# A change to a kernel

A Trainium2 kernel in Tile. Each change is traced through the code before it is run; then its result is given, and at the end why.

## The inputs

From the reference program:

~~~python
D_MODEL = 1024
BATCH = 1
SEQ = 512
DEPTH = 2
N_EVEN = (DEPTH + 1) // 2
N_ODD = DEPTH // 2
RMS_EPS = 1e-6
MLA_HEADS = 8
MLA_NOPE = 64
MLA_ROPE = 32
MLA_V = 64
Q_LORA = 384
KV_LORA = 256
ROPE_BASE = 10000.0
Q_BLOCK = 128
MLA_OUT = MLA_HEADS * MLA_V
MLA_COLS = Q_LORA + KV_LORA + MLA_ROPE
RWKV_HEAD = 64
RWKV_DIM = D_MODEL // 2
RWKV_HEADS = RWKV_DIM // RWKV_HEAD
DECAY_LORA = 64
AAA_LORA = 64
GATE_LORA = 128
RWKV_GN_EPS = RWKV_HEAD * 1e-5
RWKV_COLS = 3 * RWKV_DIM + DECAY_LORA + AAA_LORA + GATE_LORA
IN_EVEN = MLA_COLS + RWKV_COLS
MIX_EVEN = MLA_OUT + RWKV_DIM
HG_K = 128
HG_HEADS = D_MODEL // HG_K
HG_V = D_MODEL // HG_HEADS
HG_QK_DIM = HG_HEADS * HG_K
HG_V_DIM = HG_HEADS * HG_V
HG_CHUNK = 32
IN_ODD = 2 * HG_QK_DIM + 2 * HG_V_DIM
FFN_HIDDEN = -(-8 * D_MODEL // (3 * 256)) * 256
kernel_name = 'hybrid_mla_rwkv7_hgrn2_adaln'
_first_inputs = setup_inputs
~~~

The reference program's inputs, by name, type and shape:

~~~text
x: float32 [1, 512, 1024]
c: float32 [1, 1024]
positions: int32 [1, 512]
ada_w: float32 [2, 1024, 6144]
ada_b: float32 [2, 6144]
norm_mix: float32 [2, 1024]
norm_ffn: float32 [2, 1024]
w_in_even: float32 [1, 1024, 2464]
mla_q_norm: float32 [1, 384]
mla_w_uq: float32 [1, 384, 768]
mla_kv_norm: float32 [1, 256]
mla_w_ukv: float32 [1, 256, 1024]
rwkv_mu: float32 [1, 1792]
rwkv_w0: float32 [1, 512]
rwkv_w2: float32 [1, 64, 512]
rwkv_a0: float32 [1, 512]
rwkv_a2: float32 [1, 64, 512]
rwkv_g2: float32 [1, 128, 512]
rwkv_k_k: float32 [1, 512]
rwkv_k_a: float32 [1, 512]
rwkv_r_k: float32 [1, 8, 64]
rwkv_ln_w: float32 [1, 512]
rwkv_ln_b: float32 [1, 512]
w_out_even: float32 [1, 1024, 1024]
w_in_odd: float32 [1, 1024, 4096]
hg_lb_logits: float32 [2, 1024]
hg_out_norm: float32 [1, 128]
w_out_odd: float32 [1, 1024, 1024]
ffn_w_gate: float32 [2, 1024, 2816]
ffn_w_up: float32 [2, 1024, 2816]
ffn_w_down: float32 [2, 2816, 1024]
final_norm: float32 [1024]
~~~

## The kernel

This version passes the check below. Parts that the changes do not touch are left out, as marked.

~~~python
from contextlib import ExitStack
from itertools import cycle
import numpy as np
import concourse.bass as bass
import concourse.tile as tile
from concourse import mybir
F32 = mybir.dt.float32
F32R = mybir.dt.float32r
I32 = mybir.dt.int32
NX = 2
MJ, MK = 2, 1
HEAD_OUT = (1, 2, 2, 3)
ADA_A = [1, 2, 1, 0]
ADA_H = [1, 3, 2, 2, 5, 2, 1, 4]
BF16 = mybir.dt.bfloat16
U8 = mybir.dt.uint8
AF = mybir.ActivationFunctionType
ALU = mybir.AluOpType
AX = mybir.AxisListType
PSUM = bass.MemoryType.PSUM
P = 128
T = 512
D = 1024
KT = 8
NB = 4
HID = 2816
HT = 22
C_DEC = float(np.exp(-0.5))
EPS = 1e-6
SCALE = 96.0 ** -0.5
NEG = -1.0e30
TWO_PI = 6.283185307179586
PI2_A = 6.28125
MAGIC = 12582912.0
def _cut(v, bits):
    m, e = np.frexp(v)
    return float(np.ldexp(np.floor(m * 2.0 ** bits), e - bits))
PI2_B = _cut(TWO_PI - PI2_A, 11)
PI2_C = float(np.float32(TWO_PI - PI2_A - PI2_B))
INV_FREQ = np.array([
    1.0, 0.5623413324356079, 0.3162277638912201, 0.17782793939113617, 0.10000000149011612,
    0.05623412877321243, 0.03162277862429619, 0.017782794311642647, 0.009999999776482582,
    0.005623413249850273, 0.003162277862429619, 0.0017782794311642647, 0.0010000000474974513,
    0.000562341301701963, 0.0003162277862429619, 0.00017782794020604342], np.float32)
class Cols:
    def __init__(self):
        self.at, self.n = {}, 0
    def add(self, name, n):
        self.at[name] = (self.n, n)
        self.n += n
PRM = Cols()
for _n, _k in (("ada_b", 96), ("norm_mix", 16), ("norm_ffn", 16), ("final_norm", 8),
               ("q_norm", 3), ("kv_norm", 2), ("mu", 14), ("w0", 4), ("a0", 4), ("k_k", 4),
               ("k_a", 4), ("r_k", 4), ("ln_b", 4), ("ln_w", 4), ("lb", 16), ("out_norm", 1)):
    PRM.add(_n, _k)
CST = Cols()
for _n, _k in (("ident", 128), ("cent", 128), ("BB", 128), ("B2", 2), ("invf", 1), ("phase", 1)):
    CST.add(_n, _k)
MSK = Cols()
for _n, _k in (("rw", 256), ("hg", 80), ("diag", 32)):
    MSK.add(_n, _k)
def _const_arrays():
    c = np.zeros((P, CST.n), np.float32)
    m = np.zeros((P, MSK.n), np.float32)
    i = np.arange(P)
    def put(a, cols, name, v):
        o, n = cols.at[name]
        a[:, o:o + n] = v
    put(c, CST, "ident", np.eye(P))
    causal = np.where(np.arange(T)[None] <= i[:, None] + 3 * P, 0.0, NEG).astype(np.float32)
    put(c, CST, "BB", i[:, None] // 64 == i[None] // 64)
    put(c, CST, "cent", np.eye(P) - (i[:, None] // 64 == i[None] // 64) / 64.0)
    e = (i[:64, None] % 32 == i[None] % 32).astype(np.float32)
    put(c, CST, "B2", np.stack([i < 64, i >= 64], 1))
    f = np.concatenate([INV_FREQ, INV_FREQ, -INV_FREQ, INV_FREQ])
    put(c, CST, "invf", np.concatenate([f, f])[:, None])
    ph = np.concatenate([np.full(32, np.pi / 2), np.zeros(32)])
    put(c, CST, "phase", np.concatenate([ph, ph])[:, None])
    s, t = i[:, None] % 64, i[None] % 64
    even = np.where(i[None] < 64, s <= t, s < t)
    odd = np.where(i[None] < 64, s < t, s <= t)
    put(m, MSK, "rw", np.concatenate([even, odd], 1))
    s = i[:, None]
    lv = []
    s, j = s % 32, np.arange(32)
    for b in (1, 2, 4, 8, 16):
        tr = j[(j // b) % 2 == 1][None]
        lv.append((s // b + 1 == tr // b) & ((s // b) % 2 == 0))
    put(m, MSK, "hg", np.concatenate(lv, 1))
    put(m, MSK, "diag", s == j[None])
    return c, m, e, causal
def _build(tc, I, out, dbg=None):
    nc = tc.nc
    with ExitStack() as ctx:
        _body(ctx, tc, nc, I, out, dbg or {})
def _body(ctx, tc, nc, I, out, dbg):
    V, S_, G, TE = nc.vector, nc.scalar, nc.gpsimd, nc.tensor
    cnt = [0]
    def nm(s):
        cnt[0] += 1
        return f"{s}_{cnt[0]}"
    def pools(stack, *specs, space=None):
        def make(bufs, n=T, dt=F32):
            tag = nm("p")
            kw = {"space": space} if space else {}
            pool = stack.enter_context(tc.tile_pool(name=tag, bufs=bufs, **kw))
            return lambda d=None: pool.tile([P, n], d or dt, tag=tag, name=nm("t"))
        return [make(*sp) if isinstance(sp, tuple) else make(sp) for sp in specs]
    cp = ctx.enter_context(tc.tile_pool(name="cp", bufs=1))
    WR, WH, WL = pools(ctx, (2, 1024), (2, 1024, F32R), (2, 1024, F32R))
    tp = ctx.enter_context(tc.tile_pool(name="tp", bufs=8))
    X_, = pools(ctx, 8)
    TB = {1: 4, 2: 4, 4: 8, 8: 6}
    def t_(n, dt=F32, own=""):
        return tp.tile([P, n], dt, tag=f"t{n}{own}", name=nm("t"), bufs=4 if own else TB[n])
    def dump(name, ap):
        if name in dbg:
            nc.sync.dma_start(out=dbg[name], in_=ap)
    def load(pool, name, n, dt=F32):
        t = pool.tile([P, n], dt, name="c_" + name)
        nc.sync.dma_start(out=t, in_=I[name])
        return t
    cond = cp.tile([P, D], F32, name="cond")
    nc.sync.dma_start(out=cond[0:1], in_=I["c"])
    xT = [X_() for _ in range(KT)]
    for k in range(KT):
        nc.sync.dma_start(out=xT[k], in_=I["xT"][k])
    prm = load(cp, "prm", PRM.n)
    cst = cp.tile([P, CST.n], F32, name="cst")
    nc.sync.dma_start(out=cst[:, :P], in_=I["cst"][:, :P])
    ones, means = cp.tile([P, 1], F32, name="ones"), cp.tile([P, 2], F32, name="means")
# ... lines 132 to 134 left out
    msk = cp.tile([P, MSK.n], U8, name="msk")
    def pr(name, j=0, n=1):
        o, _ = PRM.at[name]
        return prm[:, o + j:o + j + n]
    def cs_(name):
        o, n = CST.at[name]
        return cst[:, o:o + n]
    def mk(name, j=0, n=None):
        o, w = MSK.at[name]
        return msk[:, o + j:o + j + (n or w)]
    ident = cs_("ident")
    blk = lambda b: slice(b * P, (b + 1) * P)
    c4 = lambda t: t.rearrange("p (c t) -> p c t", c=4)
    c8 = lambda t: t.rearrange("p (c t) -> p c t", c=8)
    def split(raw, hi, lo, n=T):
        S_.copy(hi[:, :n], raw[:, :n])
        V.tensor_tensor(out=lo[:, :n], in0=raw[:, :n], in1=hi[:, :n].bitcast(F32), op=ALU.subtract)
    wsets, wnext = [(WR, WH, WL)], [0]
    def wload(ap, n, keep=False):
        wnext[0] += 1
        R, H, L = wsets[wnext[0] % len(wsets)]
        raw = R()
        nc.sync.dma_start(out=raw[:, :n], in_=ap)
        hi, lo = H(), L()
        split(raw, hi, lo, n)
        return (hi, lo, raw) if keep else (hi, lo)
    def mm3(ps, w, offs, xs, first=True, last=True):
        n = len(offs)
        hi, lo = w
        for q, o in enumerate(offs):
            xh, xl = xs[q]
            a, b = hi[:, o:o + P], lo[:, o:o + P]
            TE.matmul(ps, a, xh, start=first and q == 0, stop=False)
            TE.matmul(ps, b, xh, start=False, stop=False)
            TE.matmul(ps, a, xl, start=False, stop=last and q == n - 1)
    OFF = [k * P for k in range(KT)]
    early = []
    def dense(PA, ap, xs):
        w = early.pop(0) if early else wload(ap, len(xs) * P)
        ps = PA()
        mm3(ps, w, OFF[:len(xs)], xs)
        return ps
    def rsqrt(src, n, mul, add, cap=None, own=""):
        v = t_(n, own=own)
        V.tensor_scalar(out=v, in0=src, scalar1=mul, scalar2=add, op0=ALU.mult, op1=ALU.add)
        y = t_(n, I32, own)
        V.tensor_scalar(out=y, in0=v.bitcast(I32), scalar1=-0.5, scalar2=float(0x5F3759DF), op0=ALU.mult, op1=ALU.add)
        y = y.bitcast(F32)
        a = t_(n, own=own)
        V.scalar_tensor_tensor(out=a, in0=y, scalar=-0.5, in1=y, op0=ALU.mult, op1=ALU.mult)
        V.tensor_tensor(out=a, in0=a, in1=v, op=ALU.mult)
        z = t_(n, own=own)
        V.scalar_tensor_tensor(out=z, in0=a, scalar=1.5, in1=y, op0=ALU.add, op1=ALU.mult)
        V.tensor_tensor(out=a, in0=z, in1=z, op=ALU.mult)
        V.tensor_tensor(out=a, in0=a, in1=v, op=ALU.mult)
        V.scalar_tensor_tensor(out=v, in0=a, scalar=-10.0 / 3.0, in1=a, op0=ALU.add, op1=ALU.mult)
        V.tensor_scalar(out=v, in0=v, scalar1=0.375, scalar2=1.875, op0=ALU.mult, op1=ALU.add)
        y = t_(n, own=own)
        V.tensor_tensor(out=y, in0=z, in1=v, op=ALU.mult)
# ... lines 194 to 196 left out
    def transpose4(ps, src):
        for b in range(NB):
            TE.transpose(ps[:, blk(b)], src[:, blk(b)], ident)
    class Stats:
        def __init__(self, n, alloc):
            self.n, self.alloc, self.acc, self.last = n, alloc, None, None
        def close(self):
            V.tensor_tensor(out=self.acc, in0=self.acc, in1=self.last, op=ALU.add)
            self.last = None
        def add(self, x):
            if self.acc is None:
                self.acc = self.last
            elif self.last is not None:
                V.tensor_tensor(out=self.acc, in0=self.acc, in1=self.last, op=ALU.add)
            self.last = self.alloc()
            S_.activation(self.last, x, AF.Square)
        def end(self, PB):
            ps = PB()
            ts = [t for t in (self.acc, self.last) if t is not None]
            for t in ts:
                for b in range(NB):
                    TE.matmul(ps[:, b:b + 1], t[:, blk(b)], ones, start=t is ts[0] and b == 0,
                              stop=t is ts[-1] and b == NB - 1)
            return rsqrt(ps[:, :NB], NB, 1.0 / self.n, EPS)
    def token_bc(y, PB):
        ps = PB()
        for b in range(NB):
            TE.matmul(ps[:, blk(b)], y[:, b:b + 1].to_broadcast([P, P]), ident, start=b == 0, stop=b == NB - 1)
        return ps
    S_.activation(cond[0:1], cond[0:1], AF.Silu)
    half_b = cp.tile([P, 96], F32, name="half_b")
    V.tensor_single_scalar(out=half_b, in_=pr("ada_b", 0, 96), scalar=0.5, op=ALU.mult)
    mods = [cp.tile([P, 48], F32, name=f"mod{l}") for l in range(2)]
    gA = [[cp.tile([P, KT], F32, name=f"gA{l}{s}") for s in range(2)] for l in range(2)]
    def ada(l, j, alloc):
# ... lines 232 to 241 left out
        if q == 1:
            S_.activation(mod, a[:, 0:1], AF.Identity, bias=pr("ada_b", i))
        else:
            S_.activation(a, a, AF.Identity, bias=half_b[:, i:i + 1], accum_out=mod)
        for s, name, o in ((0, "norm_mix", 8), (1, "norm_ffn", 32)):
# ... lines 247 to 249 left out
    def mod_tile(l, s, k, rb, M_, H_):
        sh = 24 * s + k
        u = M_()
        V.scalar_tensor_tensor(out=u, in0=xT[k], scalar=gA[l][s][:, k:k + 1], in1=rb, op0=ALU.mult, op1=ALU.mult)
        b = mods[l][:, sh:sh + 1]
        hi, lo = H_(), H_()
        S_.activation(hi, u, AF.Identity, bias=b)
        V.scalar_tensor_tensor(out=lo, in0=u, scalar=b, in1=hi.bitcast(F32), op0=ALU.add, op1=ALU.subtract)
        return hi, lo
    def norm_h(l, s, y, M_, H_, PB):
        rb = token_bc(y, PB)
        return [mod_tile(l, s, k, rb, M_, H_) for k in range(KT)]
    def residual(ps, k, gate, stats):
        V.scalar_tensor_tensor(out=xT[k], in0=ps, scalar=gate, in1=xT[k], op0=ALU.mult, op1=ALU.add)
        if stats:
            stats.add(xT[k])
    def ahead(l, s, ap, nxt, xg, ps, bp, rb):
        hi, lo, raw = wload(ap, D, keep=True)
        for k in range(KT):
            mm3(ps, (hi, lo), [k * P], [xg[k]], first=k == 0, last=k == KT - 1)
# ... lines 270 to 272 left out
        b = t_(1, own="b")
        S_.copy(b, bp[:, 0:1])
        early.extend(wload(n, D) for n in nxt)
        def end():
            w = WR()
            t, rbs = w[:, :T], w[:, T:]
            S_.copy(rbs, rb)
            V.tensor_tensor(out=t, in0=ps, in1=rbs, op=ALU.mult)
            return t, b, rbs
        return end
    def scaled(l, s, k, alloc):
        g = gA[l][s][:, k:k + 1]
        hi, lo = alloc(), alloc()
        S_.activation(hi, xT[k], AF.Copy, scale=g)
        V.scalar_tensor_tensor(out=lo, in0=xT[k], scalar=g, in1=hi.bitcast(F32), op0=ALU.mult, op1=ALU.subtract)
        return hi, lo
    def ffn(l, rb, first, extra=(), nxt=None):
        with ExitStack() as st:
            M_, A_, AD = pools(st, 8, (22, T, F32R), (2, 1024))
            PA = lambda: next(banks)()
            todo = list(extra)
            due = [0.0]
            def more(n):
                due[0] += n
                while todo and due[0] >= 1:
                    due[0] -= 1
                    ada(*todo.pop(0), AD)
# ... lines 300 to 304 left out
            for half in range(2):
                acts = []
                for j in range(half * nh, half * nh + nh):
                    sg = M_()
                    if j == 0:
                        S_.activation(sg, first[0], AF.Silu, bias=first[1])
                    else:
                        S_.activation(sg, dense(PA, I[f"fg{l}"][j], hs), AF.Silu)
                    V.tensor_tensor(out=sg, in0=dense(PA, I[f"fu{l}"][j], hs), in1=sg, op=ALU.mult)
                    hi, lo = A_(), A_()
                    split(sg, hi, lo)
                    acts.append((hi, lo))
                    more(MJ)
                for k in range(KT):
# ... lines 319 to 323 left out
                    if half and nxt is not None:
                        xg.append(scaled(l + 1, 0, k, H_))
                    more(MK)
            rb = token_bc(stats.end(PB), PB)
            return rb, ahead(l + 1, 0, nxt[0], nxt[1:], xg, PA(), PB(), rb) if nxt is not None else None
    later = iter(range(16, 40))
    def gates(n, alloc):
        for _ in range(n):
            ada(0, next(later), alloc)
    with ExitStack() as l0:
        AB, RP, M_ = pools(l0, (1, 8 * 1024), 21, 20)
        HR = lambda: M_(F32R)
        lp = l0.enter_context(tc.tile_pool(name="lp", bufs=1))
        yh = [None] * KT
        pairs = [None] * 4
        e_all = lp.tile([P, 32], F32, name="e_all")
        bv = [lp.tile([P, T], F32, name=f"bv{p}") for p in range(4)]
        causal = lp.tile([P, T], BF16, name="causal")
        trig = lp.tile([P, T], F32, name="trig")
        onesr = trig[0:1, :P]
        V.memset(onesr, 1.0)
        with ExitStack() as st:
            PC, = pools(st, 2, space=PSUM)
            for q in range(2):
                ps, cq = PC(), cond[:, q * T:(q + 1) * T]
                TE.matmul(ps, onesr, cq[0:1], start=True, stop=True)
                (V.tensor_copy if q else S_.copy)(cq, ps)
        A_all = AB()
        A5 = A_all.rearrange("p (e g w q f) -> p e g w q f", e=2, g=4, w=2, q=4)
        A4 = [A5[:, :, c // 2, c % 2] for c in range(8)]
        chunk = lambda t, c: t[c // 4][:, (c // 2 % 2) * 256 + (c % 2) * P:(c // 2 % 2) * 256 + (c % 2) * P + P]
        SCA, = pools(l0, (1, 1024))
        with ExitStack() as ph:
            RT, = pools(ph, 9)
            pp = ph.enter_context(tc.tile_pool(name="pp", bufs=1))
            omu = pp.tile([P, 14], F32, name="omu")
            V.tensor_scalar(out=omu, in0=pr("mu", 0, 14), scalar1=-1.0, scalar2=1.0, op0=ALU.mult, op1=ALU.add)
            oka = pp.tile([P, 4], F32, name="oka")
            V.tensor_scalar(out=oka, in0=pr("k_a", 0, 4), scalar1=-1.0, scalar2=1.0, op0=ALU.mult, op1=ALU.add)
            G.memset(A_all, 0.0)
            rst = pp.tile([P, T], F32, name="rst")
            G.memset(rst, 1.0)
            G.memset(c8(rst)[:, :, 0:1], 0.0)
            def shifted(j, ps, alloc):
                o = alloc()
                S_.activation(o, ps, AF.Copy, scale=omu[:, j:j + 1])
                V.scalar_tensor_tensor(out=o[:, 1:], in0=ps[:, :T - 1], scalar=pr("mu", j), in1=o[:, 1:],
                                       op0=ALU.mult, op1=ALU.add)
                return o
            hs = []
            with ExitStack() as st:
                PA, PP = pools(st, 6, 2, space=PSUM)
# ... lines 376 to 381 left out
                for k in range(KT):
                    ada(0, 8 + k, RP)
                    ada(0, k, RP)
                    hs.append(mod_tile(0, 0, k, rb, M_, HR))
                    w = wload(I["win0a"][k], 768)
                    for j in range(6):
                        mm3(ps6[j], w, [j * P], [hs[k]], first=k == 0, last=k == KT - 1)
                pre = {j: shifted(j, ps6[j], RT if j == 0 else RP if j in (1, 4) else X_) for j in (5, 4, 0, 2, 3, 1)}
            PS, PT, PO = pools(l0, 2, 1, 1, space=PSUM)
            PP, PA1, PA2 = pools(ph, 1, 1, 2, space=PSUM)
            banks = cycle((PA2, PA2, PA1))
            PA = lambda: next(banks)()
# ... lines 394 to 404 left out
            def rw_prep(p, d, wa):
                k, r, v = d["k"], d["r"], d["v"]
                zw = PT()
                TE.matmul(zw, w2a2[0:64, blk(p)], wa[0:64], start=True, stop=True)
                sw = RT()
                S_.activation(sw, zw, AF.Sigmoid, bias=pr("w0", p))
                za = PO()
                TE.matmul(za, w2a2[64:128, blk(p)], wa[64:128], start=True, stop=True)
                a = RT()
                S_.activation(a, za, AF.Sigmoid, bias=pr("a0", p))
# ... lines 415 to 440 left out
                k2 = cs
                V.tensor_scalar(out=k2, in0=a, scalar1=pr("k_a", p), scalar2=oka[:, p:p + 1],
                                op0=ALU.mult, op1=ALU.add)
                V.tensor_tensor(out=k2, in0=k2, in1=k, op=ALU.mult)
                rk = k
                V.scalar_tensor_tensor(out=rk, in0=r, scalar=pr("r_k", p), in1=k2, op0=ALU.mult, op1=ALU.mult)
                yield
                bp = PP()
                TE.matmul(bp, cs_("BB"), rk, start=True, stop=True)
                V.tensor_tensor(out=bv[p], in0=bp, in1=v, op=ALU.mult)
                S_.activation(bv[p], bv[p], AF.Identity, bias=pr("ln_b", p))
                ar, bk = [RP(), RP()], [RP(), RP()]
                g2v = lambda t, q: t[:, 256 * q:256 * q + 256].rearrange("p (g t) -> p g t", g=2)
                g4v = lambda t, q: t[:, 256 * q:256 * q + 256].rearrange("p (g w t) -> p g w t", g=2, w=2)
                inner = lambda t: t.rearrange("p (g x) -> p g x", g=2)[:, :, 64:192]
                inner4 = lambda t: t.rearrange("p (g w t) -> p g w t", g=2, w=4)[:, :, 1:3, :]
                outer = lambda t: t.rearrange("p (g w t) -> p g w t", g=2, w=4)[:, :, 0:4:3, :]
                for q in range(2):
                    V.tensor_tensor(out=inner(ar[q])[:, :, 1:], in0=g2v(kk, q)[:, :, 1:],
                                    in1=g2v(pw, q)[:, :, :P - 1], op=ALU.mult)
                    V.tensor_tensor(out=inner4(ar[q])[:, :, :, 0:1], in0=g4v(kk, q)[:, :, :, 0:1],
                                    in1=pm[:, 4 * q:4 * q + 4].rearrange("p (g w) -> p g w", g=2).unsqueeze(3),
                                    op=ALU.mult)
                    V.tensor_tensor(out=outer(ar[q]), in0=g4v(r, q), in1=g4v(pw, q), op=ALU.mult)
                V.scalar_tensor_tensor(out=kk, in0=kk, scalar=-1.0, in1=a, op0=ALU.mult, op1=ALU.mult)
                for q in range(2):
                    V.tensor_tensor(out=inner(bk[q]), in0=g2v(kk, q), in1=g2v(pi, q), op=ALU.mult)
                    V.tensor_tensor(out=outer(bk[q]), in0=g4v(k2, q), in1=g4v(pi, q), op=ALU.mult)
                pairs[p] = dict(ar=ar, bk=bk, v=v)
            sc = SCA()
            sc5 = sc.rearrange("p (j g h) -> p g h j", j=32, g=4)
            def a_mats(p):
                for hp in range(2):
                    rows = slice(64 * hp, 64 * hp + 64)
                    for w in range(2):
                        ps = (PT, PO)[w]()
                        for g in range(4):
                            c = 2 * g + w
                            TE.matmul(ps[:, blk(g)], chunk(pairs[p]["bk"], c)[rows], chunk(pairs[p]["ar"], c)[rows],
                                      start=g == 0, stop=g == 3)
                        dst = A5[:, hp, :, w, p]
                        V.copy_predicated(dst, mk("rw", P * w, P).unsqueeze(1).to_broadcast([P, 4, P]), c4(ps))
                        o = 64 - 64 * w
                        for b in range(2):
                            rr = slice(o + 32 * b, o + 32 * b + 32)
                            S_.copy(sc5[rr, :, 4 * hp + p], dst[rr, :, o + 32 * b:o + 32 * b + 32])
            proj = lambda j, alloc: pre[j] if j < 6 else shifted(j, dense(PA, I["win0"][j - 6], hs), alloc)
            wa = proj(0, RT)
            S_.activation(wa[0:64], wa[0:64], AF.Tanh)
            todo = iter(())
            for p in range(4):
                d = {}
                d["k"] = proj(2 + 3 * p, X_)
                next(todo, None)
                d["r"] = proj(3 + 3 * p, X_)
                for _ in todo:
                    pass
                if p:
                    a_mats(p - 1)
                d["v"] = proj(4 + 3 * p, RP)
                if p == 0:
                    sg = proj(1, RP)
                    S_.activation(sg, sg, AF.Sigmoid)
                todo = rw_prep(p, d, wa)
                next(todo)
                gates(ADA_A[p], RP)
            for _ in todo:
                pass
            a_mats(3)
        with ExitStack() as ph:
            RM, = pools(ph, 4)
            Rm = []
            with ExitStack() as st:
                SC, GS = pools(st, (2, 1024), (2, 256))
                tmp_, = pools(st, (2, 1024))
                PG, = pools(st, 2, space=PSUM)
                u, f = SC(), SC()
                V.transpose(u, sc)
                G.memset(f, 0.0)
                G.memset(f[:, 0:1024:33], 1.0)
                def at(t, row, col, *dims):
                    return bass.AP(tensor=t.tensor, offset=t.offset + 32 * row + col,
                                   ap=[list(t.ap[0])] + [list(d) for d in dims])
                for s in range(15):
                    n, m = 15 - s, s + 1
                    d = tmp_()[:, :2 * n * m].rearrange("p (b t m) -> p b t m", b=2, t=n)
                    V.tensor_tensor(out=d, in0=at(u, s + 1, s, (528, 2), (32, n), (0, m)),
                                    in1=at(f, s, 0, (528, 2), (0, n), (1, m)), op=ALU.mult)
                    rows = at(f, s + 1, 0, (528, 2), (32, n), (1, m))
                    V.tensor_tensor(out=rows, in0=rows, in1=d, op=ALU.add)
                y = tmp_()[:, :256].rearrange("p (t m) -> p t m", t=16)
                for m in range(0, 16, 4):
                    n = 16 - m
                    d = tmp_()[:, :64 * n].rearrange("p (t m s) -> p t m s", t=16, m=4)
                    V.tensor_tensor(out=d, in0=at(u, 16, m, (32, 16), (0, 4), (1, n)),
                                    in1=at(f, m, m, (0, 16), (1, 4), (32, n)), op=ALU.mult)
                    V.tensor_reduce(out=y[:, :, m:m + 4], in_=d, axis=AX.X, op=ALU.add)
                ya = y[:, 0:1, 0:1]
                for t in range(0, 16, 4):
                    n = t + 4
                    d = tmp_()[:, :64 * n].rearrange("p (t m s) -> p t m s", t=4, m=16)
                    V.tensor_tensor(out=d, in0=at(f, 16 + t, 16, (32, 4), (0, 16), (1, n)),
                                    in1=at(ya, 0, 0, (0, 4), (1, 16), (16, n)), op=ALU.mult)
                    V.tensor_reduce(out=at(f, 16 + t, 0, (32, 4), (1, 16)), in_=d, axis=AX.X, op=ALU.add)
                rc, tn = SCA(), SC()
                V.transpose(tn, f.rearrange("p (t m) -> p m t", t=32))
                V.transpose(rc, f)
                blocks = lambda t, g: t.rearrange("p (j g h) -> p g h j", j=32, g=4)[:, g]
                for g in range(4):
                    gp = PG()
                    for w in range(2):
                        o = 64 - 64 * w
                        for h in range(8):
                            TE.matmul(gp[o + 32:o + 64, h * 32:h * 32 + 32],
                                      A4[2 * g + w][o:o + 32, h // 4, h % 4, o + 32:o + 64],
                                      blocks(tn, g)[o:o + 32, h], start=True, stop=True,
                                      tile_position=(o, o + 32))
                    gs = GS()
                    for o in (0, 64):
                        S_.copy(gs[o + 32:o + 64], gp[o + 32:o + 64, :256])
                    wp_ = PG()
                    for o in (0, 64):
                        for h in range(8):
                            TE.matmul(wp_[o:o + 32, h * 32:h * 32 + 32], gs[o + 32:o + 64, h * 32:h * 32 + 32],
                                      blocks(rc, g)[o + 32:o + 64, h], start=True, stop=True,
                                      tile_position=(o + 32, o))
                    r = RM()
                    G.memset(r, 0.0)
                    r3 = r.rearrange("p (h t) -> p h t", h=8)
                    for o in (0, 64):
                        S_.copy(r3[o:o + 32, :, 0:32], blocks(rc, g)[o:o + 32])
                        S_.copy(r3[o + 32:o + 64, :, 32:64], blocks(rc, g)[o + 32:o + 64])
                        V.tensor_copy(r3[o:o + 32, :, 32:64],
                                      wp_[o:o + 32, :256].rearrange("p (h t) -> p h t", h=8))
                    Rm.append(r3)
            with ExitStack() as st:
                XS, YS, YN, UV, BN, SN = pools(st, 1, 2, 1, 3, 2, (2, 256))
                PX, PU, PT_ = pools(st, 2, 1, 1, space=PSUM)
                sb = SCA()
                G.memset(sb, 0.0)
                sbd = [sb[:, 512 * i:512 * i + 512] for i in range(2)]
                bd = lambda t, q: t.rearrange("p (q v) -> p q v", q=4)[64 * q:64 * q + 64, :, 64 * q:64 * q + 64]
                for p in range(4):
                    yh[4 + p] = (RP(F32R), RP(F32R))
                def natural(g):
                    ps = PT_()
                    for p in range(4):
                        TE.matmul(ps[:, blk(p)], pairs[p]["v"][:, blk(g)], cs_("cent"), start=p == 0, stop=p == 3)
                    ev, od = UV(), UV()
                    S_.copy(ev[0:64], ps[0:64])
                    S_.copy(od[64:128], ps[64:128])
                    G.memset(ev[64:128], 0.0)
                    G.memset(od[0:64], 0.0)
                    return ev, od
                h64 = lambda h: slice(64 * h, 64 * h + 64)
                e3 = e_all.rearrange("p (q c) -> p q c", q=4)
                state = [None]
                def chain(c, uv, bn):
                    w = c % 2
                    o, yo = (0, 64) if w else (64, 0)
                    orow = slice(o, o + 64)
                    ps = PX()
                    if c:
                        for p in range(4):
                            TE.matmul(ps[:, blk(p)], chunk(pairs[p]["ar"], c), sbd[c % 2][:, blk(p)],
                                      start=p == 0, stop=False)
                    for h in range(8):
                        TE.matmul(ps[orow, h64(h)], A4[c][:, h % 2, h // 2, orow], uv[:, h64(h)],
                                  start=c == 0 and h == 0, stop=h == 7, tile_position=(0, o))
                    xs = XS()
                    S_.copy(xs[orow], ps[orow])
                    ups = PU()
                    for h in range(8):
                        TE.matmul(ups[orow, h64(h)], Rm[c // 2][orow, (h % 2) * 4 + h // 2], xs[orow, h64(h)],
                                  start=h == 0, stop=h == 7, tile_position=(o, o))
                    V.tensor_copy(uv[orow], ups[orow])
                    if c < 7:
                        sps = PU()
                        for h in range(8):
                            TE.matmul(sps[64 * (h % 2):64 * (h % 2) + 64, h64(h // 2)], bn[:, h64(h)], uv[:, h64(h)],
                                      start=h < 2, stop=h >= 6, tile_position=(0, 64 * (h % 2)))
                        ec = e3[:, :, c:c + 1].to_broadcast([P, 4, 64])
                        q4 = lambda t: t.rearrange("p (q v) -> p q v", q=4)
                        new = sbd[(c + 1) % 2]
                        t = sps[:, :256]
# ... lines 626 to 628 left out
                        for q in range(2):
                            rows = slice(64 * q, 64 * q + 64)
                            V.tensor_tensor(out=bd(new, q), in0=q4(t)[rows], in1=ec[rows], op=ALU.mult)
                        if c < 6:
                            state[0] = SN()
                            V.tensor_tensor(out=q4(state[0]), in0=q4(t), in1=ec, op=ALU.mult)
                    return ps, yo
                def finish(c, uv, xy, yo, ys):
                    yrow = slice(yo, yo + 64)
                    for h in range(8):
                        TE.matmul(xy[yrow, h64(h)], A4[c][:, h % 2, h // 2, yrow], uv[:, h64(h)],
                                  start=c == 0 and h == 0, stop=h == 7, tile_position=(0, yo))
                    S_.copy(ys[yrow], xy[yrow])
                def group_norm(g, ys):
                    b8 = lambda t: t.unsqueeze(2).to_broadcast([P, 8, 64])
                    sq = YN()
                    S_.activation(sq, ys, AF.Square)
                    var = t_(8)
                    V.tensor_reduce(out=var, in_=c8(sq), axis=AX.X, op=ALU.add)
                    rs = rsqrt(var, 8, 1.0 / 64, 64e-5)
                    V.tensor_tensor(out=c8(ys), in0=c8(ys), in1=b8(rs), op=ALU.mult)
                    ps = PT_()
                    transpose4(ps, ys)
# ... lines 652 to 659 left out
                    for p in range(4):
                        hi, lo = yh[4 + p]
                        S_.copy(hi[:, blk(g)], yf[:, blk(p)])
                        V.tensor_tensor(out=lo[:, blk(g)], in0=yf[:, blk(p)], in1=hi[:, blk(g)].bitcast(F32),
                                        op=ALU.subtract)
                def keys(c):
                    ps = PT_()
                    for p in range(4):
                        TE.transpose(ps[:, blk(p)], chunk(pairs[p]["bk"], c), ident)
                    bn = BN()
                    S_.copy(bn, ps)
                    return bn
                nat = {}
                bns = {}
                done = None
                for c in range(8):
# ... lines 676 to 678 left out
                    uv = nat[c // 2][c % 2]
                    bn = keys(c) if c < 7 else None
                    xy, yo = chain(c, uv, bn)
                    if done:
# ... lines 683 to 691 left out
        V.tensor_scalar(out=ang, in0=ang, scalar1=cs_("invf"), scalar2=None, op0=ALU.mult)
        n = pos.bitcast(F32)
        def reduce(turn, consts):
            V.tensor_scalar(out=n, in0=ang, scalar1=1.0 / turn, scalar2=MAGIC, op0=ALU.mult, op1=ALU.add)
            V.tensor_scalar(out=n, in0=n, scalar1=-MAGIC, scalar2=None, op0=ALU.add)
            for c in consts:
                V.scalar_tensor_tensor(out=ang, in0=n, scalar=-c, in1=ang, op0=ALU.mult, op1=ALU.add)
        reduce(TWO_PI * 4096.0, [c * 4096.0 for c in (PI2_A, PI2_B, PI2_C)])
        reduce(TWO_PI, (PI2_A, PI2_B, PI2_C))
        V.tensor_scalar(out=ang, in0=ang, scalar1=cs_("phase"), scalar2=None, op0=ALU.add)
        reduce(TWO_PI, (TWO_PI,))
        V.tensor_scalar(out=ang, in0=ang, scalar1=3.1415925, scalar2=-3.1415925, op0=ALU.min, op1=ALU.max)
# ... lines 704 to 706 left out
        sums = PO()
        for j in range(5):
            ps = dense(PS, I["winl"][j], hs)
            gain = pr("kv_norm", j) if j < 2 else pr("q_norm", j - 2)
            hi, lo = (HR(), HR()) if j < 2 else (X_(F32R), X_(F32R))
            S_.activation(hi, ps, AF.Copy, scale=gain)
            V.scalar_tensor_tensor(out=lo, in0=ps, scalar=gain, in1=hi.bitcast(F32), op0=ALU.mult, op1=ALU.subtract)
            lat.append((hi, lo))
            sq = X_()
            S_.activation(sq, ps, AF.Square)
            if j in (0, 2):
                acc = sq
            else:
                V.tensor_tensor(out=acc, in0=acc, in1=sq, op=ALU.add)
            if j in (1, 4):
# ... lines 722 to 726 left out
        ps = dense(PS, I["winl"][5], hs)
        kr = M_()
        S_.copy(kr[0:64], ps[0:64])
        rkq = lp.tile([P, 12], F32, name="rkq")
        rs = rsqrt(sums[:, :8], 8, 1.0, EPS, own="l")
        V.tensor_copy(rkq[:, :8], rs)
        V.tensor_single_scalar(out=rkq[:, 8:12], in_=rs[:, 4:8], scalar=-SCALE, op=ALU.mult)
        V.tensor_tensor(out=kr[0:64], in0=kr[0:64], in1=trig[0:64], op=ALU.mult)
        kr4, em = PS(), M_()
        nc.sync.dma_start(out=em[0:64, :P], in_=I["E"])
        TE.matmul(kr4, em[0:64, :P], kr[0:64], start=True, stop=True)
        kT = [M_(), M_()]
        for q in range(2):
            rope = slice(64, 128) if q == 0 else slice(0, 64)
            S_.copy(kT[q][rope], kr4[rope])
        wv = wload(I["wv"], 1024)
        vn = [M_() for _ in range(NB)]
        for b in range(NB):
            ps = PS()
            for k in range(2):
                (ch, cl), cols = ckv[k], slice(k * T, (k + 1) * T)
                TE.matmul(ps, ch[:, blk(b)], wv[0][:, cols], start=k == 0, stop=False)
                TE.matmul(ps, ch[:, blk(b)], wv[1][:, cols], start=False, stop=False)
                TE.matmul(ps, cl[:, blk(b)], wv[0][:, cols], start=False, stop=k == 1)
            S_.activation(vn[b], ps, AF.Copy, scale=rkq[:, b:b + 1])
        rbk = M_()
        V.tensor_copy(c4(rbk), rkq[:, 0:4].unsqueeze(2).to_broadcast([P, NB, P]))
        ps = PO()
        transpose4(ps, rbk)
        S_.copy(rbk, ps)
        halves = [(slice(64 * q, 64 * q + 64), slice(64 - 64 * q, 128 - 64 * q)) for q in range(2)]
        mla = {}
        o_pairs = []
        def scores(h, i):
            par = h % 2
            nope, rope = halves[par]
            if i == 0 and par == 0:
# ... lines 764 to 766 left out
                for q in range(2):
                    V.tensor_tensor(out=kT[q][halves[q][0]], in0=kps[halves[q][0]], in1=rbk[halves[q][0]], op=ALU.mult)
                o_pairs.append(X_())
            if i == 0:
                qps = PS()
                mm3(qps, mla["w"], [par * 384 + k * P for k in range(3)], cq)
                qt = M_()
                S_.copy(qt[nope], qps[nope])
                V.tensor_tensor(out=qt[rope], in0=qps[rope], in1=trig[rope], op=ALU.mult)
                mla["q"], mla["sum", h] = qt, t_(4)
            nk = (i + 1) * P
            sps = PS()
            TE.matmul(sps[:, :nk], mla["q"][:, blk(i)], kT[par][:, :nk], start=True, stop=True)
            mn = t_(1)
            V.tensor_tensor_reduce(out=sps[:, :nk], in0=sps[:, :nk], in1=causal[:, 3 * P - i * P:], scale=rkq[:, 8 + i:9 + i],
# ... lines 782 to 786 left out
        def values(h, i, pt):
# ... lines 788 to 794 left out
            pT = M_()
            S_.copy(pT[:, :nk], tps[:, :nk])
            for j in range(i + 1):
                TE.matmul(ops[:, i * 64:(i + 1) * 64], pT[:, blk(j)], vn[j][:, h * 64:(h + 1) * 64],
                          start=j == 0, stop=j == i)
            if i == NB - 1:
                rc = t_(4)
                V.reciprocal(rc, mla["sum", h])
                V.tensor_tensor(out=o_pairs[h // 2].rearrange("p (b w v) -> p b w v", b=NB, w=2)[:, :, h % 2, :],
                                in0=ops[:, :256].rearrange("p (b v) -> p b v", b=NB),
                                in1=rc.unsqueeze(2).to_broadcast([P, NB, 64]), op=ALU.mult)
                if h % 2:
                    ps = PT()
                    transpose4(ps, o_pairs[h // 2])
                    hi, lo = HR(), HR()
                    S_.copy(hi, ps)
                    V.tensor_tensor(out=lo, in0=ps, in1=hi.bitcast(F32), op=ALU.subtract)
                    yh[h // 2] = (hi, lo)
                if h < 4:
                    gates(ADA_H[h], WR)
        PR, = pools(l0, 4, space=PSUM)
        xs = []
        def out_rwkv(n):
            for _ in range(n):
                k = len(xs)
                x = RP()
                nc.sync.dma_start(out=x, in_=I["xT"][k])
                ps = dense(PR, I["wo0"][k, :, T:], yh[4:])
                V.scalar_tensor_tensor(out=x, in0=ps, scalar=mods[0][:, 16 + k:17 + k], in1=x,
                                       op0=ALU.mult, op1=ALU.add)
                xs.append(x)
        before = None
        for h in range(8):
# ... lines 828 to 838 left out
        for k in range(KT):
# ... lines 840 to 843 left out
            stats.add(xT[k])
            xg.append(scaled(0, 1, k, HR if k < 6 else lambda: RP(F32R)))
        rb = token_bc(stats.end(PO), PO)
        first = ahead(0, 1, I["fg0"][0], [], xg, PR(), PT(), rb)()
    for k in range(KT):
        dump(f"x1_{k}", xT[k])
    wsets.append(pools(ctx, (2, 1024), (2, 1024, F32R), (2, 1024, F32R)))
    H_, = pools(ctx, (16, T, F32R))
    PA, PB, PC, PD = pools(ctx, 3, 2, 2, 1, space=PSUM)
    banks = cycle((PA, PC, PA, PC, PA, PD))
    rb, first = ffn(0, first[2], lambda: first, [(0, j) for j in range(40, 48)] + [(1, j) for j in range(48)],
                    [I["win1"][j] for j in range(1 + NX)])
    with ExitStack() as l1:
        M_, R_, C_, Z_, N_, D_, O_ = pools(l1, 8, 10, 8, (4, 256), (2, P), (2, P), (16, T, F32R))
        lp = l1.enter_context(tc.tile_pool(name="lp1", bufs=1))
        lb, olb = lp.tile([P, 8], F32, name="lb"), lp.tile([P, 8], F32, name="olb")
        l0_, l1_ = pr("lb", 0, 8), pr("lb", 8, 8)
        mx, e0, e1 = t_(8), t_(8), t_(8)
        V.tensor_tensor(out=mx, in0=l0_, in1=l1_, op=ALU.max)
        V.tensor_tensor(out=e0, in0=l0_, in1=mx, op=ALU.subtract)
        V.tensor_tensor(out=e1, in0=l1_, in1=mx, op=ALU.subtract)
        S_.activation(e0, e0, AF.Exp)
        S_.activation(e1, e1, AF.Exp)
        V.tensor_tensor(out=mx, in0=e0, in1=e1, op=ALU.add)
        V.reciprocal(mx, mx)
        V.tensor_tensor(out=e0, in0=e0, in1=mx, op=ALU.mult)
        V.tensor_tensor(out=e1, in0=e1, in1=mx, op=ALU.mult)
        V.tensor_tensor(out=e1, in0=e0, in1=e1, op=ALU.add)
        V.tensor_tensor(out=lb, in0=e1, in1=e0, op=ALU.subtract)
        V.tensor_scalar(out=olb, in0=lb, scalar1=-1.0, scalar2=1.0, op0=ALU.mult, op1=ALU.add)
# ... lines 874 to 876 left out
        def hg_head(h):
            w1 = lambda j: I["win1"][4 * h + j]
            f = R_()
            if h == 0:
                S_.activation(f, first[0], AF.Sigmoid, bias=first[1])
            else:
                S_.activation(f, dense(PA, w1(0), hs), AF.Sigmoid)
            V.tensor_scalar(out=f, in0=f, scalar1=olb[:, h:h + 1], scalar2=lb[:, h:h + 1],
# ... lines 885 to 889 left out
            vt = R_()
            S_.copy(vt, dense(PA, w1(2), hs))
            gt = R_()
            S_.activation(gt, dense(PA, w1(3), hs), AF.Silu)
            return h, f, kk, q, vt, gt
        def hg_mix(h, f, kk, q, vt, gt):
            at, ad = C_(), D_()
            G.memset(at, 0.0)
            G.memset(ad, 0.0)
            dps = PB()
            for c in range(NB):
                for w in range(0, P, 32):
                    sl = slice(c * P + w, c * P + w + 32)
                    TE.matmul(dps[w:w + 32, c * 32:c * 32 + 32], kk[:, sl], q[:, sl], start=True, stop=True,
                              tile_position=(0, w))
            V.copy_predicated(c4(ad), mk("diag").unsqueeze(1).to_broadcast([P, NB, 32]), c4(dps[:, :P]))
            V.tensor_tensor(out=q, in0=q, in1=f, op=ALU.mult)
            vn_ = C_()
            ps = PC()
            transpose4(ps, vt)
            S_.copy(vn_, ps)
            tot, nt = f, T
            for lv in range(7):
                b = 1 << lv
                half = lambda t, w: t.rearrange("p (n w b) -> p n w b", w=2, b=b)[:, :, w, :]
                lps = PB()
                if b < 32:
                    for c in range(NB):
                        for w in range(0, P, 32):
                            sl = slice(c * P + w, c * P + w + 32)
                            TE.matmul(lps[w:w + 32, c * 16:c * 16 + 16], kk[:, sl], half(q[:, sl], 1),
                                      start=True, stop=True, tile_position=(0, w))
                    V.copy_predicated(ad.rearrange("p (c n w b) -> p c n w b", c=4, w=2, b=b)[:, :, :, 1, :],
                                      mk("hg", 16 * lv, 16).rearrange("p (n b) -> p n b", b=b)
                                      .unsqueeze(1).to_broadcast([P, NB, 16 // b, b]),
                                      lps[:, :64].rearrange("p (c n b) -> p c n b", c=4, b=b))
                    if b == 16:
                        for w in range(0, P, 32):
                            S_.copy(c4(at)[w:w + 32, :, w:w + 32], c4(ad)[w:w + 32])
                else:
                    for w in range(0, P, 2 * b):
                        for c in range(NB):
                            o = c * P + w
                            TE.matmul(lps[w:w + b, c * b:(c + 1) * b], kk[:, o:o + b], q[:, o + b:o + 2 * b],
                                      start=True, stop=True, tile_position=(0, w))
                        S_.copy(c4(at)[w:w + b, :, w + b:w + 2 * b],
                                lps[w:w + b, :4 * b].rearrange("p (c t) -> p c t", c=4))
                n2 = nt // 2
                tv = tot[:, :nt].rearrange("p (n w) -> p n w", w=2)
                bc = lambda w: tv[:, :, w:w + 1].to_broadcast([P, n2, b])
                V.tensor_tensor(out=half(q, 1), in0=half(q, 1), in1=bc(0), op=ALU.mult)
                V.tensor_tensor(out=half(kk, 0), in0=half(kk, 0), in1=bc(1), op=ALU.mult)
# ... lines 942 to 946 left out
            transpose4(ps, kk)
            S_.copy(kn, ps)
            ops = PD()
            S = None
            for c in range(NB):
                sl = blk(c)
                TE.matmul(ops[:, sl], at[:, sl], vn_[:, sl], start=True, stop=c == 0)
                if c:
                    TE.matmul(ops[:, sl], q[:, sl], S, start=False, stop=True)
                if c < NB - 1:
# ... lines 957 to 964 left out
                    S = n
# ... lines 966 to 989 left out
    with ExitStack() as st:
        M_, = pools(st, 12)
# ... lines 992 to 995 left out
def _tiles(w, cols=None):
    k, n = w.shape
    return w.reshape(k // P, P, n // P, P).transpose(2, 1, 0, 3).reshape(n // P, P, k)
# ... lines 999 to 1022 left out
        rr = [r, r[:, swap]]
# ... lines 1024 to 1048 left out
def kernel(**inputs):
# ... lines 1050 to 1053 left out
    I = {k: nc.dram_tensor(f"in_{k}", v.shape, mybir.dt.from_np(v.dtype), kind="ExternalInput").ap()
         for k, v in arrays.items()}
    out = nc.dram_tensor("out_0", (KT, P, T), F32, kind="ExternalOutput").ap()
# ... lines 1057 to 1062 left out
~~~

## The check

Each version is built for the chip and then run in the instruction-level simulator with its race detector on. The run must end, and the outputs must be finite and agree with the reference within bounds. A version can fail by a data race, a semaphore race, a deadlock, NaN or inf, wrong values, a read of memory that it has not written, or a refusal by the build. The simulator fills memory that was never written with NaN and refuses most reads of bytes that still belong to an earlier tile. Tile gives a tile its slot at its first write; tiles of one tag take their slots in the order in which the code first writes them, while other ready work may be reordered; a deadlock over slots is found when the kernel is built.

## Change 1, to the kernel above

~~~diff
--- before.py
+++ after.py
@@ -77,8 +77,11 @@
     ph = np.concatenate([np.full(32, np.pi / 2), np.zeros(32)])
     put(c, CST, "phase", np.concatenate([ph, ph])[:, None])
     s, t = i[:, None] % 64, i[None] % 64
-    even = np.where(i[None] < 64, s <= t, s < t)
-    odd = np.where(i[None] < 64, s < t, s <= t)
+    far = (s < t) & (s // 16 != t // 16)
+    low = np.where(i[:, None] < 64, s < t, far)
+    even = np.where(i[None] < 64, s <= t, low)
+    low = np.where(i[:, None] < 64, far, s < t)
+    odd = np.where(i[None] < 64, low, s <= t)
     put(m, MSK, "rw", np.concatenate([even, odd], 1))
     s = i[:, None]
     lv = []
@@ -483,7 +486,7 @@
                         o = 64 - 64 * w
                         for b in range(2):
                             rr = slice(o + 32 * b, o + 32 * b + 32)
-                            S_.copy(sc5[rr, :, 4 * hp + p], dst[rr, :, o + 32 * b:o + 32 * b + 32])
+                            S_.copy(sc5[rr, :, 4 * hp + p], c4(ps)[rr, :, o + 32 * b:o + 32 * b + 32])
             proj = lambda j, alloc: pre[j] if j < 6 else shifted(j, dense(PA, I["win0"][j - 6], hs), alloc)
             wa = proj(0, RT)
             S_.activation(wa[0:64], wa[0:64], AF.Tanh)
@@ -511,8 +514,8 @@
             RM, = pools(ph, 4)
             Rm = []
             with ExitStack() as st:
-                SC, GS = pools(st, (2, 1024), (2, 256))
-                tmp_, = pools(st, (2, 1024))
+                SC, ES, XI = pools(st, (2, 1024), 2, 2)
+                tmp_, = pools(st, (2, P))
                 PG, = pools(st, 2, space=PSUM)
                 u, f = SC(), SC()
                 V.transpose(u, sc)
@@ -528,50 +531,36 @@
                                     in1=at(f, s, 0, (528, 2), (0, n), (1, m)), op=ALU.mult)
                     rows = at(f, s + 1, 0, (528, 2), (32, n), (1, m))
                     V.tensor_tensor(out=rows, in0=rows, in1=d, op=ALU.add)
-                y = tmp_()[:, :256].rearrange("p (t m) -> p t m", t=16)
-                for m in range(0, 16, 4):
-                    n = 16 - m
-                    d = tmp_()[:, :64 * n].rearrange("p (t m s) -> p t m s", t=16, m=4)
-                    V.tensor_tensor(out=d, in0=at(u, 16, m, (32, 16), (0, 4), (1, n)),
-                                    in1=at(f, m, m, (0, 16), (1, 4), (32, n)), op=ALU.mult)
-                    V.tensor_reduce(out=y[:, :, m:m + 4], in_=d, axis=AX.X, op=ALU.add)
-                ya = y[:, 0:1, 0:1]
-                for t in range(0, 16, 4):
-                    n = t + 4
-                    d = tmp_()[:, :64 * n].rearrange("p (t m s) -> p t m s", t=4, m=16)
-                    V.tensor_tensor(out=d, in0=at(f, 16 + t, 16, (32, 4), (0, 16), (1, n)),
-                                    in1=at(ya, 0, 0, (0, 4), (1, 16), (16, n)), op=ALU.mult)
-                    V.tensor_reduce(out=at(f, 16 + t, 0, (32, 4), (1, 16)), in_=d, axis=AX.X, op=ALU.add)
                 rc, tn = SCA(), SC()
                 V.transpose(tn, f.rearrange("p (t m) -> p m t", t=32))
                 V.transpose(rc, f)
                 blocks = lambda t, g: t.rearrange("p (j g h) -> p g h j", j=32, g=4)[:, g]
+                h64 = lambda h: slice(64 * h, 64 * h + 64)
                 for g in range(4):
-                    gp = PG()
-                    for w in range(2):
-                        o = 64 - 64 * w
-                        for h in range(8):
-                            TE.matmul(gp[o + 32:o + 64, h * 32:h * 32 + 32],
-                                      A4[2 * g + w][o:o + 32, h // 4, h % 4, o + 32:o + 64],
-                                      blocks(tn, g)[o:o + 32, h], start=True, stop=True,
-                                      tile_position=(o, o + 32))
-                    gs = GS()
-                    for o in (0, 64):
-                        S_.copy(gs[o + 32:o + 64], gp[o + 32:o + 64, :256])
-                    wp_ = PG()
-                    for o in (0, 64):
-                        for h in range(8):
-                            TE.matmul(wp_[o:o + 32, h * 32:h * 32 + 32], gs[o + 32:o + 64, h * 32:h * 32 + 32],
-                                      blocks(rc, g)[o + 32:o + 64, h], start=True, stop=True,
-                                      tile_position=(o + 32, o))
                     r = RM()
                     G.memset(r, 0.0)
                     r3 = r.rearrange("p (h t) -> p h t", h=8)
                     for o in (0, 64):
                         S_.copy(r3[o:o + 32, :, 0:32], blocks(rc, g)[o:o + 32])
                         S_.copy(r3[o + 32:o + 64, :, 32:64], blocks(rc, g)[o + 32:o + 64])
-                        V.tensor_copy(r3[o:o + 32, :, 32:64],
-                                      wp_[o:o + 32, :256].rearrange("p (h t) -> p h t", h=8))
+                    ep = PG()
+                    for h in range(8):
+                        for b in (0, 32):
+                            for o in (0, 64):
+                                TE.matmul(ep[o:o + 64, 64 * h + b:64 * h + b + 32],
+                                          A4[2 * g + 1 - o // 64][o + b:o + b + 32, h // 4, h % 4, o:o + 64],
+                                          blocks(tn, g)[o + b:o + b + 32, h], start=True, stop=True,
+                                          tile_position=(o + b, o))
+                    es, x = ES(), r
+                    S_.copy(es, ep)
+                    for i in range(3):
+                        xp = PG()
+                        for h in range(8):
+                            for o in (0, 64):
+                                TE.matmul(xp[o:o + 64, h64(h)], es[o:o + 64, h64(h)], x[o:o + 64, h64(h)],
+                                          start=True, stop=True, tile_position=(o, o))
+                        x = XI() if i < 2 else r
+                        V.tensor_tensor(out=x, in0=xp, in1=r, op=ALU.add)
                     Rm.append(r3)
             with ExitStack() as st:
                 XS, YS, YN, UV, BN, SN = pools(st, 1, 2, 1, 3, 2, (2, 256))
~~~

### Trace

1. Hunks in order.
- Mask `rw`: one 64×64 quadrant of each half (`even`: rows ≥64, cols ≥64; `odd`: rows <64, cols <64) changes from `s < t` to `far`.
- `a_mats`: the ScalarE copy into `sc5` reads PSUM `c4(ps)` (tags PT/PO) instead of `dst` in `A_all`.
- Pools: GS removed, ES (2×512) and XI (2×512) added, `tmp_` cut from 1024 to 128 columns.
- The VectorE loops over `y` and the lower-left block of `f` are removed, as are `gp`, `gs`, `wp_`. New are `ep` (PG, 32 matmuls), `es`, and three rounds of `xp` (PG) with an add into XI or `r`.

2. Mask. In `a_mats`, `o = 64 - 64 * w`: w=0 gives o=64 and uses `even`, whose quadrant rows 64..127 × cols 64..127 is now `far`; w=1 gives o=0 and `odd`, quadrant 0..63 × 0..63. The quadrants match. `far` keeps s<t only across different 16-blocks. Does any later reader need the dropped entries? `chain` reads `A4[c][:, .., orow]` against `uv`, where `natural` zeroes `ev[64:128]` and `od[0:64]`. For c even, w=0, orow=0..63 in `chain` (`o, yo = (0, 64) if w else (64, 0)` gives o=64 for w=0). Correction: for c even orow=64..127, and `uv=ev` has rows 64..127 zero at that point, so the changed quadrant multiplies zeros. `finish` reads columns `yrow`, 0..63 for c even, which are unchanged. For c odd the mirror holds through `od[0:64]`. The mask change reaches only the new `ep`.

3. Unmasked `sc`. The copy now carries full 32×32 blocks of `ps`, both triangles, all written by the four 128-column matmuls over 128 partitions, so finite reads. The loop reads `at(u, s + 1, s, (528, 2), (32, n), (0, m))`: rows s+1..15, column s, and the same shifted by 528 = 16·32+16. s=0: rows 1..15, col 0; s=14: row 15, col 14. Only the strict triangle of each 16×16 diagonal block is used, which the old mask passed unchanged. The reader of `at(u, 16, m, ...)` is removed. The other triangle is transposed but never used in arithmetic.

4. Two readers of one bank. `V.copy_predicated` reads `c4(ps)` on all 128 partitions and `S_.copy` now reads the same bank, with the RAW edge through `dst` gone. The Trainium skill, page "PSUM — Partial Sum Buffer", states that a ScalarE read and a VectorE read in one bank × quadrant collide. Tile serializes any same-bank pair of two different engines within a tensor, and both accesses are to the one tile `ps`. That orders them. The release of the PT/PO slot waits on the added reader, which depends on nothing later, so no cycle forms. ScalarE may read PSUM; start partitions 0, 32, 64, 96.

5. `tmp_` size. `2 * n * m` with n=15−s, m=s+1: s=0 gives 30, s=7 gives 2·8·8=128, s=14 gives 30. The maximum 128 equals P, so it fits exactly.

6. SBUF. Old: GS 2 KiB + `tmp_` 8 KiB = 10 KiB. New: ES 4 + XI 4 + `tmp_` 1 = 9 KiB. Less than before. PG stays two banks.

7. Algebra. `f` is now the block-diagonal T of 16×16 inverses in each 32 block. The old code used `gp = A^T · tn`, then `gs^T · rc`, giving tn^T·A·rc with tn = rc^T. Write D for the block-diagonal rc, which `r` holds after the copies, and N for the `far` quadrant. `ep[i, b+j] = Σ_k N[b+k, i] · tn[k, j]`, so `es = N^T D^T` and `es^T · x = D N x`. The rounds give x1 = D + DND, x2, x3 = D + DND + (DN)²D + (DN)³D. With four 16-blocks (DN)⁴=0, so three rounds are exact. `2 * g + 1 - o // 64` gives w=0 for o=64 and w=1 for o=0, and `h // 4, h % 4` matches `4 * hp + p`. In round 2 `out=r, in1=r` is elementwise in place, after the reads of `r` by round 0. The values agree with the old result.

8. Slots. Per g: `ep` takes PG slot A, xp0 slot B, xp1 slot A after the `es` copy, xp2 slot B after add 0. XI: x1, x2 in two slots, x1 freed after xp1's matmuls. Every release precedes its need, so no deadlock.

9. The `ep` matmuls. K=32, M=64, N=32, `tile_position=(o + b, o)`; row start equals the operand partition o+b and column start equals the output partition o, which is legal. For h=0 the issue order is:
- (b0,o0): row tile 0, partitions 0..63, cols 0..31
- (b0,o64): row tile 64, partitions 64..127, cols 0..31
- (b32,o0): row tile 32, partitions 0..63, cols 32..63
- (b32,o64): row tile 96, partitions 64..127, cols 32..63

For h=7 the same with cols 448..511. All are in the single tile `ep`, one bank. The first and third write quadrants 0 and 1 of that bank from different row tiles, 0 and 32; the second and fourth write quadrants 2 and 3 from row tiles 64 and 96. Is anything between them? They write disjoint columns, and Tile gives two TensorE instructions queue order only, which does not suffice across row tiles. The Trainium skill, page "TensorE: Matmul & The Clock Gate", states that matmuls on different row groups run concurrently, starting about 4 ns apart. The page "PSUM — Partial Sum Buffer" states that writes from different row tiles of one tiling mode into one bank × quadrant raise the collision at four or more fp32 columns; here there are 32. The removed `gp` and `wp_` loops paired each row tile with its own quadrant, (0,32)/(64,96) and (32,0)/(96,64), so no quadrant had two row tiles. The new loop loses that property, and no semaphore line sits in it. This is an unordered PSUM bank conflict at g=0, h=0.

10. The `xp` matmuls. Row tile 0 writes partitions 0..63 and row tile 64 writes 64..127: one row tile per quadrant. Each is `start=True, stop=True`, so cleared bits harm nothing, and all 128×512 elements are written before the add reads them. `es` is fully written from a fully written `ep`.

11. Weighing. Values, space, slots and initialisation close. The open fault is step 9, present in program order on every schedule, at the third matmul into the first `ep`. The cross-engine read of step 4 comes earlier but is ordered by Tile. The forecast is a PSUM bank conflict between row tiles 0 and 32, reported as a data race.

Verdict before the run: it fails with a data race (chance of passing: 22 in 100).

### Result

The version failed with a data race.

~~~text
PsumBankConflict: PSUM bank conflict (core 0): PE WRITE(t_338_1453) and the earlier PE WRITE(t_338_1453) both use PSUM bank 4, partitions 0-31, and nothing orders them: the earlier instruction is PE instruction #634 and engine PE is only synchronized with PE instructions through #623. PSUM collision: two Tensor Engine matmuls from different row tiles (stationary operands at SBUF partitions 0 and 32, tiling mode 32x64) write the same PSUM bank quadrant (partitions 0-63 and 0-63) without ordering. The PE array runs different row tiles of one tiling mode concurrently; on trn2 this is NRT error 1004 (PSUM_COLLISION) at 4 or more fp32 columns per matmul and silently wrong sums at 1-2 columns.
Prior Instruction I-1454 :  PE Matmult wait:S[DVE_49]>=336 out=[dt.float32@t_338_1453_set:[[512, 64], [1, 32]]] in=[dt.float32@t_336_1444_set:[[1024, 32], [32, 32]], dt.float32@t_19_140_set+512:[[8192, 32], [1, 64]]] start_tensor_calc=True stop_tensor_calc=True tile_size=(32, 64) tile_position=(0, 0) 
Current Instruction I-1456 :  PE Matmult out=[dt.float32@t_338_1453_set+32:[[512, 64], [1, 32]]] in=[dt.float32@t_336_1444_set+32768:[[1024, 32], [32, 32]], dt.float32@t_19_140_set+262656:[[8192, 32], [1, 64]]] start_tensor_calc=True stop_tensor_calc=True tile_size=(32, 64) tile_position=(32, 0) 
~~~

## Trying a fix

Step 9 found this fault: PE #634 (I-1456, `h=0`, `b=32`, `o=0`, row tile 32) writes the bank quadrants that I-1454 (`b=0`, row tile 0) wrote in `t_338_1453`, the first `ep`. Each `b` needs its own `PG` tile, so that two live banks separate the row tiles.

~~~diff
--- before.py
+++ after.py
@@ -544,14 +544,16 @@
                         S_.copy(r3[o:o + 32, :, 0:32], blocks(rc, g)[o:o + 32])
                         S_.copy(r3[o + 32:o + 64, :, 32:64], blocks(rc, g)[o + 32:o + 64])
-                    ep = PG()
+                    eps = [PG(), PG()]
                     for h in range(8):
                         for b in (0, 32):
                             for o in (0, 64):
-                                TE.matmul(ep[o:o + 64, 64 * h + b:64 * h + b + 32],
+                                TE.matmul(eps[b // 32][o:o + 64, 64 * h + b:64 * h + b + 32],
                                           A4[2 * g + 1 - o // 64][o + b:o + b + 32, h // 4, h % 4, o:o + 64],
                                           blocks(tn, g)[o + b:o + b + 32, h], start=True, stop=True,
                                           tile_position=(o + b, o))
                     es, x = ES(), r
-                    S_.copy(es, ep)
+                    for b in (0, 32):
+                        S_.copy(es.rearrange("p (h t) -> p h t", h=8)[:, :, b:b + 32],
+                                eps[b // 32].rearrange("p (h t) -> p h t", h=8)[:, :, b:b + 32])
                     for i in range(3):
                         xp = PG()
~~~

Row tiles 0 and 64 now share one bank in different quadrants, and 32 and 96 share the other. The two copies fill all 512 columns of `es` and read only written columns. `PG` keeps two slots: `xp` takes them after the copies, and the next pair waits for adds that depend on nothing later. No space is added. What remains is a value error or refusal that the first fault hid, such as rounding in the three rounds. Chance of passing: 88 in 100.

The patched version passed the check.

The pass confirms that separate `PG` tiles for `b=0` and `b=32` remove the conflict, and that values, slots and build hold; the patched version was not run on a chip. The text before the patch gave the number #634 to I-1456; the message gives it to the earlier instruction, which is I-1454. The patch cures the fault and keeps the whole change. With `PG` at two slots, the next `g` can write its `eps[1]` only after the last add of the previous `g`.

## Why change 1 failed

The rule is from the Trainium skill, page "PSUM — Partial Sum Buffer": TensorE writes from different row tiles of one tiling mode into one bank × quadrant collide, whichever columns they take, and queue order does not keep them apart. Each matmul here writes 32 columns, so a chip would be harmed too (not run). The removed `gp` and `wp_` loops were safe because each quadrant had one row tile.

The trace in hindsight. Step 9 decided it, naming the pair that the check then reported, with its row tiles and its place in the loop.

Step 2 wrote "For c even, w=0, orow=0..63"; it is 64..127, as the same step then corrected. Step 2 also took `uv=ev` for even c, though `nat` is filled in left-out lines, and did not say so.

The trace named no second fault. The patched version keeps the mask, the two readers of `ps` (step 4), the 128-column `tmp_` (step 5) and the three rounds (step 7), so those doubts close in the simulator; on a chip, not run.

To carry over. When a change adds or reshapes matmuls with `tile_position`, list row tile, PSUM tile and output quadrants for each one. Two row tiles of one tiling mode must not write one bank × quadrant with queue order alone, even at disjoint columns: separate PSUM tiles, one row tile per quadrant or an explicit order keeps them apart.
